# A change to a kernel

A Trainium2 kernel in raw Bass. Each change is traced through the code before it is run; then its result is given, and at the end why.

## The inputs

From the reference program:

~~~python
D_MODEL = 1024
BATCH = 1
SEQ = 1024
DEPTH = 1
DEC_BATCH = 8
DEC_SEQ = 8
PAST_LEN = 1024
PAGE_SIZE = 128
N_HEADS = 8
HEAD_DIM = 64
V_DIM = 2 * HEAD_DIM
QK_WIDTH = N_HEADS * 2 * HEAD_DIM
ATTN_WIDTH = N_HEADS * V_DIM
POOL_WINDOWS = (2, 4, 8, 16)
N_POOL_GROUPS = len(POOL_WINDOWS)
POOL_WIDTH = 1024
POOL_GROUP = POOL_WIDTH // N_POOL_GROUPS
POOL_BUF = max(POOL_WINDOWS) - 1
D_FF = 2816
CONV_W = 3
FFN_BUF = CONV_W - 1
Q_BLOCK = 128
EPS = 1e-6
NEG = -1e30
IN_WIDTH = 2 * QK_WIDTH + ATTN_WIDTH + POOL_WIDTH + 2 * D_MODEL
SPLITS = (QK_WIDTH, 2 * QK_WIDTH, 2 * QK_WIDTH + ATTN_WIDTH,
          2 * QK_WIDTH + ATTN_WIDTH + POOL_WIDTH,
          2 * QK_WIDTH + ATTN_WIDTH + POOL_WIDTH + D_MODEL)
kernel_name = "diffattn_pool_gated_hybrid_step"
~~~

The reference program's inputs, by name, type and shape:

~~~text
x_prompt: float32 [1, 1024, 1024]
x_sample: float32 [8, 8, 1024]
cache_k: float32 [1, 80, 128, 8, 128]
cache_v: float32 [1, 80, 128, 8, 128]
state_pool: float32 [1, 8, 15, 1024]
state_ffn_conv: float32 [1, 8, 2, 5632]
page_table: int32 [8, 8]
norm_mix: float32 [1, 1024]
w_in: float32 [1, 1024, 6144]
q_norm: float32 [1, 2, 64]
k_norm: float32 [1, 2, 64]
lambda_q1: float32 [1, 64]
lambda_k1: float32 [1, 64]
lambda_q2: float32 [1, 64]
lambda_k2: float32 [1, 64]
head_norm: float32 [1, 8, 128]
w_pool: float32 [1, 4, 256, 256]
pool_scale: float32 [1, 4, 256]
w_attn_branch: float32 [1, 1024, 1024]
w_pool_branch: float32 [1, 1024, 1024]
w_out: float32 [1, 1024, 1024]
norm_ffn: float32 [1, 1024]
w_up: float32 [1, 1024, 5632]
conv_w: float32 [1, 3, 5632]
conv_b: float32 [1, 5632]
w_down: float32 [1, 2816, 1024]
~~~

## The kernel

This version passes the check below. Parts that the changes do not touch are left out, as marked.

~~~python
from contextlib import ExitStack
import concourse.bass as bass
from concourse import mybir
F32 = mybir.dt.float32
F32R = mybir.dt.float32r
I32 = mybir.dt.int32
ALU = mybir.AluOpType
ACT = mybir.ActivationFunctionType
AX = mybir.AxisListType
P = 128
EPS = 1e-6
NEG = -1e30
# ... lines 13 to 19 left out
):
# ... lines 21 to 23 left out
    NB, NS = x_sample.shape[0], x_sample.shape[1]
    NSAMP = NB * NS
    TOK = SEQ + NSAMP
    QT = SEQ // P
    TT = QT + 1
    NH, VD = cache_k.shape[3], cache_k.shape[4]
    HD = VD // 2
    PAGE = cache_k.shape[2]
    NPG = page_table.shape[1]
    NPHYS = cache_k.shape[1]
    PASTK = NPG * PAGE
# ... lines 35 to 39 left out
    assert (D, SEQ, NH, VD, PAGE, NSAMP, QT) == (NH * VD, QT * P, 8, P, P, 64, 8)
# ... lines 41 to 43 left out
    def rows(t):
        return P if t < QT else NSAMP
# ... lines 46 to 78 left out
    qT_s = const("qT_s", [P, NH, NSAMP])
    kT_s = const("kT_s", [P, NH + 1, NSAMP])
# ... lines 81 to 115 left out
    pgt_at = X_END - fit(NB * NPG)
    assert r.at <= pgt_at
    pgt = at("pgt", [1, NB * NPG], I32, pgt_at)
# ... lines 119 to 124 left out
    with ctx:
        PS = ctx.enter_context(nc.psum_tensor("PS", [P, 8, 512], F32))
# ... lines 127 to 145 left out
        dve_step = sem("dve_step")
# ... lines 147 to 271 left out
        def pe_head(e, h, slot, proj):
            for s in range(TT):
# ... lines 274 to 288 left out
                def matmuls(between):
                    if proj:
                        pe_project(e, h + 1, 1 - slot, s, between)
                    else:
                        pe_chunk(e, s, between)
# ... lines 294 to 336 left out
        def act_evac_qk(e, n, slot, g, use, parts=(0, 1)):
            for part in parts:
                dst, dst_s = ((qT, qT_s), (kT, kT_s))[part]
                e.wait_ge(b7_full, use + part + 1)
                w = 3 * P if g < 2 else 2 * P + NSAMP
# ... lines 342 to 361 left out
        def act_head(e, h, slot, proj, split, stored):
            for s in range(TT):
# ... lines 364 to 372 left out
                def take_matmuls():
                    if proj:
                        act_evac_projection(e, h + 1, 1 - slot, s, stored)
                    else:
                        act_chunk(e, s)
# ... lines 378 to 449 left out
        def dve_sumsq_qk(e, step, n, slot, g):
# ... lines 451 to 453 left out
            e.tensor_reduce(ss[:, 0:12].rearrange("p (t c) -> p t c", t=3),
                            sq[:, :, :].rearrange("p t (c d) -> p t c d", d=HD), AX.X, ALU.add).then_inc(sumsq_qk, 1)
# ... lines 456 to 460 left out
        def dve_max(e, step, h, s):
# ... lines 462 to 464 left out
            step(e.tensor_tensor(diag, diag, causal[:, :].unsqueeze(1).to_broadcast([P, 2, P]), ALU.add))
            step(e.tensor_reduce(row_max[:, s % 2, :], scores_ps[:, :, 0:n], AX.X, ALU.max))
            e.tensor_scalar(negm[:, s % 2, :], row_max[:, s % 2, :], -SCALE, None, ALU.mult).then_inc(negm_ready, 1)
        def dve_probs(e, step, h, s):
# ... lines 469 to 474 left out
            e.scalar_tensor_tensor(out=E[b][:, 0, 0:n], in0=E[b][:, 1, 0:n], scalar=rden[:, b, 1:2],
                                   in1=E[b][:, 0, 0:n], op0=ALU.mult, op1=ALU.add).then_inc(p_ready, 1)
# ... lines 477 to 491 left out
        def dve_phase1(e, step):
            e.memset(sst[:, :, :], 1.0).then_inc(sst_set, 1)
            for slot in range(2):
                step(e.memset(raw[slot][NSAMP:P, QT, :], 0.0))
# ... lines 496 to 509 left out
            e.tensor_reduce(lam_s[:, 0:2], lam_v[:, 0:2, :], AX.X, ALU.add).then_inc(lam_step, 1)
            e.wait_ge(lam_step, 2)
            step(e.tensor_tensor(neglam[:, :], lam_s[:, 3:4], lam_s[:, 2:3], ALU.subtract))
            step(e.tensor_scalar(neglam[:, :], neglam[:, :], -LAMBDA_INIT, None, ALU.add))
# ... lines 514 to 519 left out
            step(e.tensor_scalar(lam_s[:, 0:1], neglam[:, :], -1.0, None, ALU.add))
            step(e.tensor_tensor(coef[:, :], coef[:, :], lam_s[:, 0:1], ALU.mult))
            step(e.tensor_scalar(coef[:, :], coef[:, :], 1.0, None, ALU.add))
# ... lines 523 to 531 left out
        def pool_rstd(e, step, dst, src, width, n):
            step(e.tensor_tensor(dst, src, inv_n[n][:, 0:width], ALU.mult))
            step(e.tensor_tensor(dst, dst, eps_t[0:dst.shape[0], 0:width], ALU.add))
# ... lines 535 to 566 left out
        def pool_constants(e, step):
# ... lines 568 to 577 left out
            for s in (kv_st[0], kv_st[1], o_st, os_st[0], os_st[1], st_st, os_full, os_copied, pt_free,
                      exp_done, pts_copied):
# ... lines 580 to 624 left out
        def sp_store_kv(e, h, slot):
            e.wait_ge(gained_qk, h * 3 + 3)
            for dst_p, dst_s, x in ((k_prompt, k_sample, 1), (v_prompt, v_sample, 2)):
                e.dma_start(dst_p[0, 0][:, bass.ds(h, 1), :].rearrange("(t p) a d -> p t (a d)", p=P),
                            raw[slot][:, 0:QT, x * VD:(x + 1) * VD]).then_inc(kv_st[slot], 16)
                e.dma_start(dst_s[0][:, :, bass.ds(h, 1), :].rearrange("b q a d -> (b q) (a d)"),
                            raw[slot][0:NSAMP, QT, x * VD:(x + 1) * VD]).then_inc(kv_st[slot], 16)
# ... lines 632 to 637 left out
            sp_load_x(e, 0)
            e.dma_start(gain_x[:, :], norm_mix[0:1, :].to_broadcast([P, D])).then_inc(gain_x_ld, 16)
            sp_load_w0(e, 0)
            sp_load_x(e, 1)
            sp_load_w0(e, 1)
            sp_load_w0(e, 2)
            sp_load_x(e, 2)
            for c in range(2):
                e.dma_start(gain_qk[:, c * HD:(c + 1) * HD], q_norm[0, c:c + 1, :].to_broadcast([P, HD])).then_inc(gain_ld, 16)
                e.dma_start(gain_qk[:, VD + c * HD:VD + (c + 1) * HD], k_norm[0, c:c + 1, :].to_broadcast([P, HD])).then_inc(gain_ld, 16)
            e.dma_start(pgt[:, :], page_table.rearrange("b n -> (b n)").rearrange("(a n) -> a n", a=1)
                        ).then_inc(pg_ld, 16)
            for t in range(3, TT):
                sp_load_x(e, t)
            e.wait_ge(w_tail, 3)
            sp_load_w(e, 1)
            e.wait_ge(sumsq_qk, 2)
            for i, v in enumerate((lambda_q1, lambda_q2, lambda_k1, lambda_k2)):
                e.dma_start(sq[:, 0, i * HD:(i + 1) * HD], v[0:1, :].to_broadcast([P, HD])).then_inc(lam_ld, 16)
            with e.Fori(0, NH // 2 - 1) as i:
                for slot in range(2):
                    e.wait_ge(w_tail, (i * 2 + slot) * 3 + 6)
                    sp_load_w(e, i * 2 + slot + 2)
                    sp_store_kv(e, i * 2 + slot, slot)
            fm_load(e, 0, gate_cols(0), lambda: e.wait_ge(w_tail, 3 * NH))
            sp_store_kv(e, NH - 2, 0)
            fm_load(e, 1, gate_cols(1))
            fm_load(e, 2, gate_cols(2))
        HALF_PG = NPG // 2
        STREAM = X0
        RING = STREAM + 5 * fit(KT, P)
        R3 = RING + 2 * fit(TOK)
        R2U = R3 + fit(KT, TOK)
        R2 = R2U + fit(KT, TOK)
        r = Region(RING, R3)
        k_pg = [r(f"k_pg{j}", [P, NH * VD]) for j in range(2)]
        r = Region(R2U, raw_at[1])
        assert R2U >= raw_at[0]
        k_pg += [r(f"k_pg{j}", [P, NH * VD]) for j in range(2, 4)]
        HG = NH // 2
        QG = 6 * NS
        q_blk = [r(f"q_blk{i}", [P, HG * 2 * QG]) for i in range(2)]
        r = Region(raw_at[1], pgt_at)
        v_pg = [r(f"v_pg{j}", [P, NH * VD]) for j in range(5)]
        ktp = [r(f"ktp{i}", [P, HG * PAGE]) for i in range(4)]
        es = [r(f"es{i}", [P, PASTK + PAGE]) for i in range(2)]
        s_new = r("s_new", [P, 2, NSAMP])
        window = r("window", [P, 2 * NSAMP])
        pts = [r(f"pts{i}", [P, NPG if i < 1 else 1, NH * NS]) for i in range(2)]
        v_new = r("v_new", [P, NH * VD])
        os_sb = [r(f"os_sb{i}", [P, 2 * VD]) for i in range(2)]
        pick_r = [r(f"pick_r{i}", [P, NH * NS]) for i in range(2)]
        smax = r("smax", [P, 2, 4])
        snm = r("snm", [P, 2, 1])
        sden = r("sden", [P, 2, 4])
        ga_ring = [r(f"ga_ring{i}", [P, TOK]) for i in range(2)]
        RK, RV = len(k_pg), len(v_pg)
        B_KT, B_S, B_PTS, B_OS = 0, 2, 6, 7
        B_NEW = B_PTS
        pg_ld = sem("pg_ld")
        k_ld = [sem(f"k_ld{j}") for j in range(RK)]
        v_ld = [sem(f"v_ld{j}") for j in range(RV)]
        ga_st = [sem(f"ga_st{i}") for i in range(2)]
        vn_ld = sem("vn_ld")
        qb_ready = sem("qb_ready")
        kt_full = sem("kt_full")
        kt_copied = sem("kt_copied")
        sc_half = sem("sc_half")
        sc_new = sem("sc_new")
        snm_ready = sem("snm_ready")
        es_done = sem("es_done")
        pick_done = sem("pick_done")
        pts_full = sem("pts_full")
        pts_copied = sem("pts_copied")
        v_used = sem("v_used")
        os_full = sem("os_full")
        os_copied = sem("os_copied")
        os_st = [sem(f"os_st{i}") for i in range(2)]
        KT_PER = 2 * NPG
        N_FP = 6
# ... lines 718 to 727 stand in the diff
        def gate_cols(n):
            return w_in_cols(COL_GP + n * P if n < N_FP else COL_GA + (n - N_FP) * P)
        def pe_chunk(e, p, between):
            n, c = divmod(p, NC)
            use = NH * TT + p
            if c == 0:
                e.wait_ge(fw_tail, n + 1)
            e.wait_ge(pj_free, use + 1)
            c0, cw = CHUNKS[c]
            for kt in range(KT):
                if kt in between:
                    between[kt]()
                for w, x, first, last in ((fw_hi, act_hi, True, False), (fw_hi, act_lo, False, False), (fw_lo, act_hi, False, True)):
                    ins = e.matmul(PS[:, PJ + use % 2, 0:cw], w[n % 2][:, kt, :], x[:, kt, c0:c0 + cw],
                                   start=first and kt == 0, stop=last and kt == KT - 1)
            ins.then_inc(pj_full, 1)
        def act_chunk(e, p):
            n, c = divmod(p, NC)
            use = NH * TT + p
            c0, cw = CHUNKS[c]
            if c == 0 and n > N_FP:
                act_spill(e, n - 1)
            if c == 0 and n >= N_FP + 2:
                e.wait_ge(ga_st[(n - N_FP) % 2], 16 * ((n - N_FP) // 2))
            e.wait_ge(pj_full, use + 1)
            dst = sig_p[:, n, c0:c0 + cw] if n < N_FP else ga_ring[(n - N_FP) % 2][:, c0:c0 + cw]
            e.activation(dst, PS[:, PJ + use % 2, 0:cw], ACT.Copy).then_inc(pj_free, 1)
            if c == NC - 1 and n + 2 <= N_U:
                fm_head(e, n + 2, n % 2)
        def act_spill(e, n):
            m = n - N_FP
            e.wait_ge(pj_free, 2 + NH * TT + NC * (n + 1))
            e.dma_start(ga_dram[:, m, :], ga_ring[m % 2][:, :]).then_inc(ga_st[m % 2], 16)
        def pool_chunk(e, p):
            n, c = divmod(p, NC)
            if c == NC - 1 and n + 2 <= N_U:
                fm_tail(e, n + 2, n % 2)
                e.wait_ge(fw_tail, n + 3)
        def sp_chunk(e, p):
            n, c = divmod(p, NC)
            if c == 0 and n >= 1 and n + 2 <= N_U:
                fm_load(e, n + 2, gate_cols(n + 2) if n + 2 < N_U else w_in_cols(COL_U))
        def phase1_over(e):
            e.wait_ge(b7_free, b_use(NH - 1, False, ("o", TT - 1)) + 1)
            e.wait_ge(o_st, NH * 16 + 1)
            for i in range(2):
                e.wait_ge(kv_st[i], NH // 2 * 64 + 1)
        def pe_key_page(e, b, j):
            g = b * NPG + j
            e.wait_ge(k_ld[g % RK], 16 * (g // RK + 1))
            for odd in range(2):
                idx = 2 * j + odd
                e.wait_ge(kt_copied, b * KT_PER + idx - 1 if idx else b * KT_PER)
                for q in range(HG):
                    h = 2 * q + odd
                    ins = e.transpose(PS[:, B_KT + odd, q * PAGE:(q + 1) * PAGE], k_pg[g % RK][:, h * VD:(h + 1) * VD], ident[:, :])
                ins.then_inc(kt_full, 1)
        def queries(b, h):
            return q_blk[b % 2][:, h // 2 * 2 * QG + h % 2 * 4 * NS:][:, 0:4 * NS]
        def pe_page_scores(e, b, j):
            if j == 0:
                e.wait_ge(qb_ready, b + 1)
                e.wait_ge(es_done, b)
            for odd in range(2):
                idx = 2 * j + odd
                e.wait_ge(kt_copied, b * KT_PER + idx + 1)
                for q in range(HG):
                    ins = e.matmul(PS[4 * NS * q:4 * NS * (q + 1), B_S + j // HALF_PG, j % HALF_PG * PAGE:(j % HALF_PG + 1) * PAGE],
                                   queries(b, 2 * q + odd), ktp[idx % 4][:, q * PAGE:(q + 1) * PAGE],
                                   start=odd == 0, stop=odd == 1)
                ins.then_inc(sc_half, 1)
        def pe_new_scores(e, b):
            for odd in range(2):
                for q in range(HG):
                    h = 2 * q + odd
                    ins = e.matmul(PS[4 * NS * q:4 * NS * (q + 1), B_NEW, 0:NSAMP], queries(b, h), kT_s[:, h, :],
                                   start=odd == 0, stop=odd == 1)
# ... lines 805 to 860 stand in the diff
        def act_key_page(e, b, j):
            for odd in range(2):
                idx = 2 * j + odd
                e.wait_ge(kt_full, b * KT_PER + idx + 1)
                if b * KT_PER + idx >= 4:
                    e.wait_ge(sc_half, b * KT_PER + idx - 3)
                e.activation(ktp[idx % 4][:, :], PS[:, B_KT + odd, :], ACT.Copy).then_inc(kt_copied, 1)
        def act_sample_exp(e, b):
            par = b % 2
            e.wait_ge(snm_ready, b + 1)
            e.activation(es[par][:, 0:PASTK], PS[:, B_S:B_S + 2, :].rearrange("p a b -> p (a b)"), ACT.Exp,
                         bias=snm[:, par, :], scale=SCALE, accum_out=sden[:, par, 0:1])
            e.activation(es[par][:, PASTK:PASTK + NSAMP], s_new[:, par, :], ACT.Exp,
                         bias=snm[:, par, :], scale=SCALE, accum_out=sden[:, par, 1:2]).then_inc(es_done, 1)
        def act_take_values(e, b):
            e.wait_ge(os_st[b % 2], b // 2 * (16 * NH) + 1)
            e.wait_ge(os_full, b + 2)
# ... lines 878 to 911 stand in the diff
            step(e.tensor_tensor(smax[:, par, 2:3], smax[:, par, 0:1], smax[:, par, 1:2], ALU.max))
            e.tensor_scalar(snm[:, par, :], smax[:, par, 2:3], -SCALE, None, ALU.mult).then_inc(snm_ready, 1)
            e.wait_ge(es_done, b + 1)
            step(e.tensor_tensor(sden[:, par, 2:3], sden[:, par, 0:1], sden[:, par, 1:2], ALU.add))
            step(e.reciprocal(sden[:, par, 3:4], sden[:, par, 2:3]))
# ... lines 917 to 926 stand in the diff
            step(e.tensor_copy(window[:, NSAMP - NS:NSAMP], new_mask[:, :]))
# ... lines 928 to 938 stand in the diff
                e.wait_ge(sc_half, (b - 1) * KT_PER)
            for c in range(2):
                dst = q_blk[b % 2][:, :].rearrange("p (g r x) -> p g r x", g=HG, r=2)
                src = qT_s[:, :, :].rearrange("p (g r) t -> p g r t", g=HG)
                ins = e.tensor_copy(dst[c * HD:(c + 1) * HD, :, :, c * NS:(c + 1) * NS],
                                    src[c * HD:(c + 1) * HD, :, :, b * NS:(b + 1) * NS])
                if c == 0:
                    step(ins)
            ins.then_inc(qb_ready, 1)
            e.wait_ge(qb_ready, b + 1)
        def pool_phase2(e, step):
            e.wait_ge(b7_free, b_use(NH - 2, True, ("o", TT - 1)) + 1)
            e.wait_ge(kv_st[0], NH // 2 * 64 + 1)
            for par in range(2):
                step(e.memset(q_blk[par][:, :], 0.0))
            e.wait_ge(b7_free, b_use(NH - 1, False, ("k", 2)) + 1)
            for b in range(2):
# ... lines 956 to 967 stand in the diff
                        ).then_inc(sems[g % len(ring)], 16)
        def sp_load_keys(e, g):
            if g >= RK:
                e.wait_ge(kt_full, 2 * (g - RK) + 2)
            sp_load_page(e, g, k_pg, k_ld, cache_k)
        def sp_load_values(e, g):
            if g >= RV:
                e.wait_ge(v_used, g - RV + 1)
            sp_load_page(e, g, v_pg, v_ld, cache_v)
        def sp_load_new_values(e):
            e.dma_start(v_new[0:NSAMP, :], v_sample[0].rearrange("b q h d -> (b q) (h d)")).then_inc(vn_ld, 16)
        def after_first(j):
            return not (isinstance(j, int) and j == 0)
        def sp_phase2(e):
            e.wait_ge(pg_ld, 16)
            e.wait_ge(pj_full, NH * TT)
            for g in range(2):
                sp_load_keys(e, g)
            sp_store_kv(e, NH - 1, 1)
            e.wait_ge(b7_free, b_use(NH - 2, True, ("o", TT - 1)) + 1)
            e.wait_ge(kv_st[0], NH // 2 * 64 + 1)
            for g in range(2, RK):
                sp_load_keys(e, g)
            for p in range(TT):
                sp_chunk(e, p)
            phase1_over(e)
# ... lines 994 to 1012 stand in the diff
        for i in range(2):
            fw_at.append(r.at)
            fw_hi.append(r(f"fw_hi{i}", [P, KT, P], F32R))
            fw_lo.append(r(f"fw_lo{i}", [P, KT, P], F32R))
        dT = at("dT", [P, KT, TOK], F32, R2)
        oT = at("oT", [P, KT, TOK], F32, R2)
        m_hi = at("m_hi", [P, KT, TOK], F32R, R2)
        sa_ring = [at(f"sa_ring{i}", [P, TOK], F32, RING + i * fit(TOK)) for i in range(2)]
        m_lo = at("m_lo", [P, KT, TOK], F32R, R2U)
        sig_p = at("sig_p", [P, KT, TOK], F32, R3)
        UE = BUF + SEQ + NB * (BUF + NS)
        r = Region(R2U, R2)
        u_ext = [r(f"u_ext{i}", [P, UE]) for i in range(2)]
        u_sum = [r(f"u_sum{i}", [P, UE]) for i in range(2)]
        u_col = [r(f"u_col{i}", [P, NSAMP + BUF]) for i in range(2)]
        sp_rows = r("sp_rows", [NB * BUF, D])
        u_rows = r("u_rows", [NSAMP + BUF, D])
        r = Region(R2U, R2)
        gain_rows = r("gain_rows", [2 * KT, P])
        conv_rows = [r(f"conv_rows{i}", [4 * FT, P]) for i in range(2)]
        ffn_rows = r("ffn_rows", [P, 6, P])
        r = Region(RING, R3)
        o_tile = r("o_tile", [P, D])
        o_sq = r("o_sq", [P, D])
        r = Region(late_at, R1)
        conv_c = r("conv_c", [P, 4, 2 * FT])
        ffn_pre = r("ffn_pre", [P, 6, 8, NB * 2])
        st_col = [r(f"st_col{i}", [P, 4, 2 + 2 * NB]) for i in range(2)]
        fw_ld = sem("fw_ld")
        fw_head = sem("fw_head")
        fw_tail = sem("fw_tail")
        fm_full = sem("fm_full")
        fm_free = sem("fm_free")
        prep_ld = sem("prep_ld")
        sp_ld = sem("sp_ld")
        prep_full = sem("prep_full")
        prep_done = sem("prep_done")
        zeros_set = sem("zeros_set")
        pre_full = sem("pre_full")
        pre_copied = sem("pre_copied")
        u_ready = sem("u_ready")
        d_done = sem("d_done")
        ucol_ready = sem("ucol_ready")
        ur_full = sem("ur_full")
        ur_copied = sem("ur_copied")
        ur_st = sem("ur_st")
        gp_done = sem("gp_done")
        d_head = sem("d_head")
        d_tail = sem("d_tail")
        po_head = sem("po_head")
        po_tail = sem("po_tail")
        o_ld = sem("o_ld")
        sumsq_o = sem("sumsq_o")
        rstd_o = sem("rstd_o")
        scaled_o = sem("scaled_o")
        o_tr = sem("o_tr")
        ot_done = sem("ot_done")
        o_head = sem("o_head")
        o_tail = sem("o_tail")
        sa_ld = [sem(f"sa_ld{i}") for i in range(2)]
        sa_done = sem("sa_done")
        m_sum = sem("m_sum")
        m_head = sem("m_head")
        m_tail = sem("m_tail")
        def phase2_over(e):
            e.wait_ge(os_full, NB + 1)
            for i in range(2):
                e.wait_ge(os_st[i], NB // 2 * NH * 16 + 1)
        def fm_done(e, n):
            e.wait_ge(fm_full, n + 3)
        def fm_parts(slot):
            b = 3 * slot
            return ((PS[:, b:b + 2, 0:CW], 0, 2 * CW), (PS[:, b + 2:b + 3, 0:TOK - 2 * CW], 2 * CW, TOK))
        def cols(tile, lo, hi):
            v = tile[:, lo:hi]
            return v.rearrange("p (a b) -> p a b", a=2 if lo == 0 else 1)
        def flat(tile, m):
            return tile[:, bass.ds(m, 1), :].rearrange("p a t -> p (a t)")
        def fm_load(e, n, src, also_wait=None):
            if not (isinstance(n, int) and n == 0):
# ... lines 1093 to 1145 left out
        def pe_phase3(e):
            e.wait_ge(prep_ld, PREP_LOADS * 16)
            e.wait_ge(os_copied, NB + 1)
# ... lines 1149 to 1158 left out
            def u_rows_transpose(m):
# ... lines 1160 to 1162 left out
                e.transpose(PS[0:NSAMP + BUF, 7, 0:P], u_col[m % 2][:, :], ident[:, :]).then_inc(ur_full, 1)
# ... lines 1164 to 1182 left out
            pe_o_transposes(e, 0, NSAMP)
# ... lines 1184 to 1281 left out
        def act_u_rows(e, m):
            e.wait_ge(ur_full, m + 1)
            e.activation(u_rows[:, m * P:(m + 1) * P], PS[0:NSAMP + BUF, 7, 0:P], ACT.Copy).then_inc(ur_copied, 1)
        def dve_pool_tile(e, step, m):
# ... lines 1286 to 1289 left out
            while sh < win:
                dst = u_sum[k % 2]
                a = 2 * sh - 1
                step(e.tensor_tensor(dst[:, a:UE], s[:, a:UE], s[:, a - sh:UE - sh], ALU.add))
# ... lines 1294 to 1305 left out
        def dve_normalize_o(e, step, idx, n_rows=P):
# ... lines 1307 to 1309 left out
            e.tensor_reduce(s, o_sq[0:n_rows, :].rearrange("p (h d) -> p h d", h=NH), AX.X,
                            ALU.add).then_inc(sumsq_o, 1)
# ... lines 1312 to 1320 left out
        def dve_phase3(e, step):
# ... lines 1322 to 1332 left out
            dve_normalize_o(e, step, 0, NSAMP)
# ... lines 1334 to 1345 left out
            dve_take_o(e, 0, NSAMP, SEQ)
# ... lines 1347 to 1364 left out
            def merge(m, slot, between=lambda kt: None):
# ... lines 1366 to 1374 left out
                e.tensor_tensor(sa[:, :], sa[:, :], flat(sig_p, m), ALU.add).then_inc(m_sum, 1)
# ... lines 1376 to 1388 left out
        def pool_phase3(e, step):
# ... lines 1390 to 1395 left out
            for m in range(KT):
# ... lines 1397 to 1402 left out
                e.tensor_copy(u_col[m % 2][:, 0:NSAMP].rearrange("p (b q) -> p b q", b=NB),
                              x[:, BUF + SEQ:UE].rearrange("p (b x) -> p b x", b=NB)[:, :, BUF:BUF + NS]
                              ).then_inc(ucol_ready, 1)
                e.tensor_copy(u_col[m % 2][:, NSAMP:NSAMP + BUF], x[:, SEQ:SEQ + BUF]).then_inc(ucol_ready, 1)
# ... lines 1407 to 1442 left out
        def sp_phase3(e):
            phase2_over(e)
            e.dma_start(sp_rows[:, :], state_pool[0].rearrange("b r n -> (b r) n")).then_inc(sp_ld, 16)
            e.dma_start(o_tile[0:NSAMP, :], o_dram[SEQ:TOK, :]).then_inc(o_ld, 16)
# ... lines 1447 to 1452 left out
            e.dma_start(pool_prompt[0, 0], u_rows[NSAMP:NSAMP + BUF, :]).then_inc(ur_st, 16)
# ... lines 1454 to 1562 left out
        def dve_phase4(e, step):
# ... lines 1564 to 1567 left out
            for t in range(TT):
                e.wait_ge(wo_full, t + 1)
                if t == QT:
                    e.memset(x1[NSAMP:P, t, :], 0.0)
                v = x1[0:rows(t), t, :].rearrange("p (a b) -> p a b", a=2)
                e.tensor_tensor(v, v, PS[0:rows(t), 2 * (t % 2):2 * (t % 2) + 2, :], ALU.add).then_inc(x1_done, 1)
# ... lines 1574 to 1600 left out
        f_hi = [r(f"f_hi{i}", [P, TOK + NSAMP], F32R) for i in range(4)]
# ... lines 1602 to 1638 left out
        def down_tile(u):
            i, half = divmod(u, 2)
# ... lines 1641 to 1693 left out
        def act_phase5(e):
# ... lines 1695 to 1729 left out
            e.activation(y_part[0:NSAMP, :], x1[NSAMP:P, QT, :], ACT.Copy).then_inc(y_upper, 1)
        def dve_conv(e, step, j, par, q):
# ... lines 1732 to 1740 left out
            step(e.tensor_scalar(c, ext[:, 2:FE], tap[2], tap[3], ALU.mult, ALU.add))
            step(e.scalar_tensor_tensor(out=c, in0=ext[:, 1:FE - 1], scalar=tap[1], in1=c, op0=ALU.mult, op1=ALU.add))
            e.scalar_tensor_tensor(out=c, in0=ext[:, 0:FC], scalar=tap[0], in1=c, op0=ALU.mult, op1=ALU.add
                                   ).then_inc(conv_done, 1)
        def dve_product(e, j, par, k):
# ... lines 1746 to 1751 left out
            e.tensor_tensor(f_hi[i][:, TOK:TOK + NSAMP].rearrange("p (b x) -> p b x", b=NB), samples(f_c[1], slice(0, NS)),
                            f_hi[i][:, SEQ:TOK].bitcast(F32).rearrange("p (b x) -> p b x", b=NB),
                            ALU.subtract).then_inc(f_tail, 1)
        def dve_down(e, j):
            for u, (what, t, half) in enumerate(down_uses(j)):
# ... lines 1757 to 1762 left out
                else:
                    v = x1[:, t, half * 512:(half + 1) * 512]
                    ins = e.tensor_tensor(v, v, PS[:, bank, :], ALU.add)
                ins.then_inc(dn_free, 1)
                if u == 5 and isinstance(j, int) and j == UNITS - 1:
                    e.wait_ge(y_upper, 1)
                    e.tensor_tensor(x1[0:NSAMP, QT, :], x1[0:NSAMP, QT, :], y_part[0:NSAMP, :], ALU.add).then_inc(y_added, 1)
# ... lines 1770 to 1857 left out
        def _(e):
            step = Step(e, dve_step)
# ... lines 1860 to 1875 left out
def kernel(**inputs):
# ... lines 1877 to 1891 left out
    for name in _INS:
        a = _np.ascontiguousarray(inputs[name])
        arrays[f"in_{name}_dram"] = a
        args.append(nc.dram_tensor(f"in_{name}_dram", a.shape, _mybir.dt.from_np(a.dtype), kind="ExternalInput").ap())
    for i, s in enumerate(outs):
        args.append(nc.dram_tensor(f"out_{i}_dram", s, _mybir.dt.float32, kind="ExternalOutput").ap())
# ... lines 1898 to 1900 left out
~~~

## The check

Each version is built for the chip and then run in the instruction-level simulator with its race detector on. The run must end, and the outputs must be finite and agree with the reference within bounds. A version can fail by a data race, a semaphore race, a deadlock, NaN or inf, wrong values, a read of memory that it has not written, or a refusal by the build. The simulator fills memory that was never written with NaN and refuses most reads of bytes that still belong to an earlier tile. The race detector takes semaphore waits and drains, with what follows from them, as order. Queue order serves between TensorE's matmuls and transposes, except in the row-tile case below; on another engine it does not order a compute instruction's write after an earlier compute instruction's read, whatever the distance. It also counts as data races, when nothing orders them, two engines on one PSUM bank and 32-partition quadrant, reads included; two matmuls from different row tiles of one tiling mode into one bank and quadrant; and two Pool instructions in which different Q7 cores both read or both write the same 16 partitions, the cores being counted from each operand's start partition. A wait on an engine's compute instruction covers its earlier compute instructions. Most reads of SBUF or PSUM bytes last written under another tensor's name are refused, padding included.

## Change 1, to the kernel above

~~~diff
--- before.py
+++ after.py
@@ -718,10 +718,9 @@
         N_FILL = N_FP + KT
         N_U, N_GP, N_PL, N_PB, N_AB, N_UP = N_FILL, N_FILL + KT, 3 * KT, 4 * KT, 5 * KT, 6 * KT
         NC = len(CHUNKS)
-        places = [(0, j) for j in (0, 2, 4, 6)]
-        for b in range(1, NB):
-            places += [(b, 1), (b, 3), (b, 5), (b, "v")]
-        places.append((NB, "v"))
+        V_LAG = 11
+        STEPS = NB * NPG + V_LAG
+        places = [1, 3, 5] + [b * NPG + j for b in range(1, NB) for j in (0, 2, 4, 6)] + [NB * NPG, NB * NPG + 2]
         CHUNK_AT = {place: TT + i for i, place in enumerate(places)}
         assert TT + len(places) == NC * N_FILL
         ga_dram = nc.dram_tensor("ga_scratch", [P, KT, TOK], F32, kind="Internal").ap()
@@ -805,56 +804,55 @@
             ins.then_inc(sc_new, 1)
         def pe_probs(e, b):
             e.wait_ge(pick_done, b + 1)
+            for j in range(NPG):
+                ins = e.matmul(PS[:, B_PTS, j * NH * NS:(j + 1) * NH * NS], es[b % 2][:, j * PAGE:(j + 1) * PAGE],
+                               pick_r[b % 2][:, :], start=True, stop=True)
+            ins.then_inc(pts_full, 1)
             e.wait_ge(os_copied, b + 1)
             if b == 0:
                 e.wait_ge(b7_free, b_use(NH - 1, False, ("o", TT - 1)) + 1)
             e.matmul(PS[:, B_OS, 2 * VD:2 * VD + NH * NS], es[b % 2][:, PASTK:PASTK + PAGE], pick_r[b % 2][:, :],
-                     start=True, stop=True)
-            for j in range(NPG):
-                ins = e.matmul(PS[:, B_PTS, j * NH * NS:(j + 1) * NH * NS], es[b % 2][:, j * PAGE:(j + 1) * PAGE],
-                               pick_r[b % 2][:, :], start=True, stop=True)
-            ins.then_inc(pts_full, 1)
-        def pe_values_of(e, b, pages):
-            for j in pages:
-                if j == 0:
-                    e.wait_ge(pts_copied, 2 * b + 3)
-                g = b * NPG + j
-                if j < NPG:
-                    e.wait_ge(v_ld[g % RV], 16 * (g // RV + 1))
-                else:
-                    e.wait_ge(vn_ld, 16)
-                v = v_pg[g % RV] if j < NPG else v_new
-                p = pts[0][:, j, :] if j < NPG else pts[1][:, 0, :]
-                for q in range(HG):
-                    ins = e.matmul(PS[4 * NS * q:4 * NS * q + 2 * NS, B_OS, 0:2 * VD],
-                                   p[:, 2 * NS * q:2 * NS * (q + 1)],
-                                   v[:, 2 * VD * q:2 * VD * (q + 1)], start=j == 0, stop=j == NPG)
-                if j < NPG:
-                    ins.then_inc(v_used, 1)
-                else:
-                    ins.then_inc(os_full, 1)
+                     start=True, stop=True).then_inc(pts_full, 1)
+        def pe_value_page(e, b, j):
+            if j == 0:
+                e.wait_ge(pts_copied, 2 * b + 3)
+            g = b * NPG + j
+            if j < NPG:
+                e.wait_ge(v_ld[g % RV], 16 * (g // RV + 1))
+            else:
+                e.wait_ge(vn_ld, 16)
+            v = v_pg[g % RV] if j < NPG else v_new
+            p = pts[0][:, j, :] if j < NPG else pts[1][:, 0, :]
+            for q in range(HG):
+                ins = e.matmul(PS[4 * NS * q:4 * NS * q + 2 * NS, B_OS, 0:2 * VD],
+                               p[:, 2 * NS * q:2 * NS * (q + 1)],
+                               v[:, 2 * VD * q:2 * VD * (q + 1)], start=j == 0, stop=j == NPG)
+            if j < NPG:
+                ins.then_inc(v_used, 1)
+            else:
+                ins.then_inc(os_full, 1)
+        def pages_at(step):
+            keys = divmod(step, NPG) if step < NB * NPG else None
+            scores = divmod(step - 1, NPG) if 1 <= step <= NB * NPG else None
+            values = divmod(step - V_LAG, NPG) if step >= V_LAG else None
+            return keys, scores, values
         def pe_phase2(e):
-            for b in range(NB + 1):
-                for j in range(NPG if b < NB else 0):
-                    if (b, j) in CHUNK_AT:
-                        pe_chunk(e, CHUNK_AT[b, j], {})
-                    pe_key_page(e, b, j)
-                    if b >= 1 and j == NPG - 1:
-                        pe_probs(e, b - 1)
-                    if j >= 1:
-                        pe_page_scores(e, b, j - 1)
-                if b < NB:
-                    pe_page_scores(e, b, NPG - 1)
-                else:
-                    pe_probs(e, b - 1)
-                if b >= 1:
-                    pe_values_of(e, b - 1, range(HALF_PG))
-                if b < NB:
-                    pe_new_scores(e, b)
-                if (b, "v") in CHUNK_AT:
-                    pe_chunk(e, CHUNK_AT[b, "v"], {})
-                if b >= 1:
-                    pe_values_of(e, b - 1, range(HALF_PG, NPG + 1))
+            for step in range(STEPS):
+                keys, scores, values = pages_at(step)
+                if keys:
+                    pe_key_page(e, *keys)
+                if scores:
+                    pe_page_scores(e, *scores)
+                if values:
+                    pe_value_page(e, *values)
+                    if values[1] == NPG - 1:
+                        pe_value_page(e, values[0], NPG)
+                if keys and keys[1] == NPG - 1:
+                    pe_new_scores(e, keys[0])
+                if step >= NPG and step % NPG == V_LAG % NPG - 1:
+                    pe_probs(e, (step - NPG) // NPG)
+                if step in CHUNK_AT:
+                    pe_chunk(e, CHUNK_AT[step], {})
         def act_store(e, b, par, h):
             e.dma_start(o_dram[bass.ds(SEQ + b * NS, NS), h * VD:(h + 1) * VD],
                         os_sb[par][h // 2 * 4 * NS + h % 2 * NS:, h % 2 * VD:(h % 2 + 1) * VD][0:NS, :]).then_inc(os_st[par], 16)
@@ -878,34 +876,33 @@
             e.activation(os_sb[b % 2][:, :], PS[:, B_OS, 0:2 * VD], ACT.Copy).then_inc(os_copied, 1)
         def act_phase2(e):
             e.wait_ge(o_st, NH * 16 + 1)
-            for b in range(NB + 1):
-                if b >= 2:
-                    e.wait_ge(os_copied, b)
-                for j in range(NPG if b < NB else 0):
-                    if (b, j) in CHUNK_AT:
-                        act_chunk(e, CHUNK_AT[b, j])
-                    act_key_page(e, b, j)
-                    if b >= 2:
-                        act_store(e, b - 2, b % 2, j)
-                if b < NB:
-                    act_sample_exp(e, b)
-                if (b, "v") in CHUNK_AT:
-                    act_chunk(e, CHUNK_AT[b, "v"])
-                if b >= 1:
-                    act_take_values(e, b - 1)
+            for step in range(STEPS):
+                keys, scores, values = pages_at(step)
+                if keys:
+                    act_key_page(e, *keys)
+                if scores and scores[1] == NPG - 1:
+                    act_sample_exp(e, scores[0])
+                if values and values[1] == NPG - 1:
+                    act_take_values(e, values[0])
+                if values and values[0] >= 1 and values[1] < 4:
+                    if values[1] == 0:
+                        e.wait_ge(os_copied, values[0] + 1)
+                    for h in range(2 * values[1], 2 * values[1] + 2):
+                        act_store(e, values[0] - 1, (values[0] - 1) % 2, h)
+                if step in CHUNK_AT:
+                    act_chunk(e, CHUNK_AT[step])
             act_spill(e, N_FILL - 1)
             e.wait_ge(os_copied, NB + 1)
-            for b in (NB - 2, NB - 1):
-                for h in range(NH):
-                    act_store(e, b, b % 2, h)
+            for h in range(NH):
+                act_store(e, NB - 1, (NB - 1) % 2, h)
         def dve_keys(e, step, b):
             par = b % 2
+            e.wait_ge(sc_new, b + 1)
+            e.tensor_tensor(s_new[:, par, :], PS[:, B_NEW, 0:NSAMP], window[:, NSAMP - NS - b * NS:2 * NSAMP - NS - b * NS],
+                            ALU.add).then_inc(dve_step, 1)
             e.wait_ge(sc_half, b * KT_PER + KT_PER)
             e.tensor_reduce(smax[:, par, 0:1], PS[:, B_S:B_S + 2, :].rearrange("p a b -> p (a b)"), AX.X,
                             ALU.max).then_inc(dve_step, 1)
-            e.wait_ge(sc_new, b + 1)
-            e.tensor_tensor(s_new[:, par, :], PS[:, B_NEW, 0:NSAMP], window[:, NSAMP - NS - b * NS:2 * NSAMP - NS - b * NS],
-                            ALU.add).then_inc(dve_step, 1)
             step.n = step.n + 2
             e.wait_ge(dve_step, step.n)
             step(e.tensor_reduce(smax[:, par, 1:2], s_new[:, par, :], AX.X, ALU.max))
@@ -917,10 +914,11 @@
             step(e.tensor_tensor(sden[:, par, 3:4], sden[:, par, 3:4], coef[:, :], ALU.mult))
             e.tensor_scalar(pick_r[par][:, :], pick[:, 0:NH * NS], sden[:, par, 3:4], None, ALU.mult).then_inc(pick_done, 1)
         def dve_pages(e, b):
-            e.wait_ge(pts_full, b + 1)
+            e.wait_ge(pts_full, 2 * b + 1)
             e.wait_ge(os_full, b + 1)
+            e.tensor_copy(pts[0][:, :, :].rearrange("p a b -> p (a b)"), PS[:, B_PTS, :]).then_inc(pts_copied, 1)
+            e.wait_ge(pts_full, 2 * b + 2)
             e.tensor_copy(pts[1][:, 0, :], PS[:, B_OS, 2 * VD:2 * VD + NH * NS]).then_inc(pts_copied, 1)
-            e.tensor_copy(pts[0][:, :, :].rearrange("p a b -> p (a b)"), PS[:, B_PTS, :]).then_inc(pts_copied, 1)
         def dve_phase2(e, step):
             e.wait_ge(kt_full, 1)
             step(e.memset(window[:, :], NEG))
@@ -928,11 +926,9 @@
             for i in range(2):
                 step(e.memset(es[i][:, PASTK + NSAMP:PASTK + PAGE], 0.0))
             step(e.memset(v_new[NSAMP:P, :], 0.0))
-            for b in range(NB + 1):
-                if b >= 1:
-                    dve_pages(e, b - 1)
-                if b < NB:
-                    dve_keys(e, step, b)
+            for b in range(NB):
+                dve_keys(e, step, b)
+                dve_pages(e, b)
         def pool_queries(e, step, b):
             if b >= 2:
                 e.wait_ge(sc_new, b - 1)
@@ -956,12 +952,12 @@
                 pool_queries(e, step, b)
             for p in range(TT):
                 pool_chunk(e, p)
-            for b in range(NB + 1):
-                if 2 <= b + 1 < NB:
+            for s in range(STEPS):
+                b, j = divmod(s, NPG)
+                if j == 1 and 2 <= b + 1 < NB:
                     pool_queries(e, step, b + 1)
-                for place in (*range(NPG), "v"):
-                    if (b, place) in CHUNK_AT:
-                        pool_chunk(e, CHUNK_AT[b, place])
+                if s in CHUNK_AT:
+                    pool_chunk(e, CHUNK_AT[s])
         def sp_load_page(e, g, ring, sems, cache):
             page = e.value_load(pgt[0:1, g:g + 1], min_val=0, max_val=NPHYS - 1)
             e.dma_start(ring[g % len(ring)][:, :], cache[0, bass.ds(page, 1)].rearrange("a p h d -> (a p) (h d)")
@@ -994,19 +990,15 @@
             for g in range(RV):
                 sp_load_values(e, g)
             sp_load_new_values(e)
-            for b in range(NB + 1):
-                for j in range(NPG if b < NB else 0):
-                    if (b, j) in CHUNK_AT:
-                        sp_chunk(e, CHUNK_AT[b, j])
-                    if b * NPG + j + RK < NB * NPG:
-                        sp_load_keys(e, b * NPG + j + RK)
-                if (b, "v") in CHUNK_AT:
-                    sp_chunk(e, CHUNK_AT[b, "v"])
-                if b == NB:
+            for step in range(STEPS):
+                if step + RK < NB * NPG:
+                    sp_load_keys(e, step + RK)
+                if step == NB * NPG:
                     sp_prefetch_phase3(e)
-                for j in range(NPG if b >= 1 else 0):
-                    if (b - 1) * NPG + j + RV < NB * NPG:
-                        sp_load_values(e, (b - 1) * NPG + j + RV)
+                if step >= V_LAG and step - V_LAG + RV < NB * NPG:
+                    sp_load_values(e, step - V_LAG + RV)
+                if step in CHUNK_AT:
+                    sp_chunk(e, CHUNK_AT[step])
         r = Region(STREAM, RING)
         fw_raw = r("fw_raw", [P, KT, P])
         fw_hi, fw_lo, fw_at = [], [], []
~~~

### Trace

1. Hunks in order.
- Constants: `V_LAG = 11`, `STEPS = NB * NPG + V_LAG`, and a new `places` list keyed by step.
- PE: `pe_probs` writes bank 6 (`B_PTS`) first, then bank 7 (`B_OS`) columns 256:320, with two `pts_full` increments. `pe_value_page` replaces the page loop. `pages_at` is new, and `pe_phase2` becomes one step loop.
- ACT: one step loop; stores of `os_sb` go two per step.
- DVE: in `dve_keys` the `sc_new` read of bank 6 comes before the `sc_half` reduce. `dve_pages` waits `pts_full` at 2b+1 and 2b+2. The loop is now keys(b), pages(b).
- Pool: a step loop with `pool_queries` at j == 1.
- SP: a step loop for `k_pg` and `v_pg` loads and chunks.

2. Constants. NB = 8 (`DEC_BATCH`), NPG = 1024/128 = 8, NS = 8, NH = 8, TT = 9, N_FILL = 6 + 8 = 14. The old list held 4 + 28 + 1 = 33 places and passed the assert, so NC * 14 = 42 and NC = 3. The new list holds 3 + 28 + 2 = 33, so the assert holds. STEPS = 64 + 11 = 75, steps 0 to 74. The places end at 64 and 66, inside the range, so every chunk is issued on each engine.

3. `pages_at`. Step 0: keys (0,0). Step 8: keys (1,0), scores (0,7). Step 11: values (0,0). Step 64: no keys, scores (7,7), values (6,5). Step 74: values divmod(63, 8) = (7,7), followed by page 8, the new values. Each page is taken once.

4. Bank 6 holds both new scores and probabilities. `pe_new_scores(b)` is at step 8b+7, `pe_probs(b)` at step 8b+10. `e.wait_ge(pick_done, b + 1)` comes after DVE's read of bank 6 in `dve_keys(b)`. Can new scores of b+1 (step 8b+15) overwrite probabilities not yet copied? Values (b,0) at step 8b+11 wait `pts_copied` at 2b+3. That semaphore is in the Pool preset list and starts at 1 on the evidence of the old thresholds, so 2b+3 covers both copies of b. Closed.

5. Bank 7. Values (b-1,7) and (b-1,8) fall at step 8(b-1)+18 = 8b+10, before `pe_probs(b)` in the same step. The matmul into columns 256:320 waits `e.wait_ge(os_copied, b + 1)`, which covers ACT's `act_take_values(b - 1)`. ACT issues that at its own step 8b+10 and needs only `os_full` b+1 and old stores. DVE reads these columns only after `pts_full` 2b+2. Closed.

6. `dve_pages(b)` overwrites `pts[0]` and `pts[1]`. `e.wait_ge(os_full, b + 1)`, with its preset of 1, proves values of b-1 finished on PE. Closed.

7. DVE order. keys(b) needs `sc_new` b+1 (step 8b+7) and `sc_half` 16b+16 (step 8b+8), and pages(b-1) before it needs `pts_full` 2b from step 8b+2. No cycle. PE scores (b+1,0) at step 8b+9 wait `es_done` b+1, which ACT gives at its step 8b+8 from `snm_ready`; DVE raises that from scores already issued. Closed.

8. `es[b % 2]` and `pick_r` reuse. ACT writes `es` for b after `snm_ready` b+1, raised after DVE passed pages(b-2), which waited both `pts_full` increments of b-2. So PE's reads of b-2 are complete. `s_new[par]` is rewritten after DVE waited `es_done` for b-2. Closed.

9. ACT stores. For values[0] = 1..7 the steps with values[1] = 0..3 store heads 0..7 of rows 0..6, and the tail stores row 7. Each `os_st` gets 4 * 8 * 16 = 512 plus the preset. Taking row b waits `b // 2 * 128 + 1`; row b-2 was stored from step 8(b-1)+11 on, before step 8b+18. Closed.

10. SP. At step s, `sp_load_keys(s + 4)` waits `kt_full` 2s+2, given by key page s. `sp_load_values(s - 6)` waits `v_used` s-10, given by value page s-11. Last value load: step 69, g = 63. The body of `sp_prefetch_phase3` is left out; its place before the last value loads is as before.

11. Pool. `pool_queries(b+1)` at step 8b+1 waits `sc_half` 16b, given at step 8b. PE needs the queries at step 8b+9. For b = 1 the chunk at step 8 stands in front of it and is ordinary refill work. Closed on the printed lines.

12. How many times does PE call `pe_probs`? The guard is `if step >= NPG and step % NPG == V_LAG % NPG - 1`, that is step ≥ 8 and step % 8 == 2. The steps are 10, 18, 26, 34, 42, 50, 58, 66 and 74, since 74 - 72 = 2 and 74 lies in `range(75)`. The argument is (step - 8) // 8: step 10 gives 0, 66 gives 7, 74 gives 66 // 8 = 8. That is nine calls for eight rows.

13. `pe_probs(e, 8)` starts with `e.wait_ge(pick_done, 9)`. The only printed increment of `pick_done` is the last line of `dve_keys`, run by `for b in range(NB)`, so 8 times. Might a preset supply the ninth? `pick_done` is not in the printed preset list, and its first wait, for 1, guards the first write of `pick_r[0]`. DVE leaves its loop after pages(7) and has no ninth row. Python indexing raises nothing for b = 8, as `es[0]` and `pick_r[0]` exist. The upper bound that old `pe_phase2` got from its b loop is absent from the guard.

14. Consequence. At step 74 PE issues values (7,7) and (7,8), which complete and raise `os_full` to 9. It then waits for `pick_done` 9. `pe_phase3` follows on the same queue and never starts, so the other engines stop on PE's later increments.

15. Weighing. Races on banks 6 and 7 and buffer reuse closed in steps 4 to 8. The ninth `pe_probs` is certain on every schedule, and nothing printed fails earlier. The forecast is a hang, with PE waiting for a `pick_done` value of 9 when the total is 8.

Verdict before the run: it deadlocks (chance of passing: 3 in 100).

### Result

The version deadlocked.

~~~text
DeadlockException: Deadlock detected!
simulate(): machine quiescent with 48 timeline(s) still parked — deadlock:
  core 0 I-12754: parked on SemWait { wait: SyncWait { sync_type: semaphore, id: 161, ant_name: Some("pick_done"), wait_mode: sem_ge_imm, wait_value: Some(9), wait_reg: None }, receive_overhead_ns: 29 }
  core 0 I-2324: parked on SemWait { wait: SyncWait { sync_type: semaphore, id: 171, ant_name: Some("fw_tail"), wait_mode: sem_ge_imm, wait_value: Some(16), wait_reg: None }, receive_overhead_ns: 0 }
  core 0 I-3135: parked on SemWait { wait: SyncWait { sync_type: semaphore, id: 176, ant_name: Some("prep_full"), wait_mode: sem_ge_imm, wait_value: Some(1), wait_reg: None }, receive_overhead_ns: 35 }
[cut]
~~~

## Trying a fix

Steps 12 to 14 found this: the parked wait on `pick_done` for 9 is the ninth `pe_probs`, at step 74. The waits on `fw_tail` 16 and `prep_full` 1 belong to other timelines, and the list is cut. The guard needs its upper bound back.

~~~diff
--- before.py
+++ after.py
@@ -850,5 +850,5 @@
                 if keys and keys[1] == NPG - 1:
                     pe_new_scores(e, keys[0])
-                if step >= NPG and step % NPG == V_LAG % NPG - 1:
+                if NPG <= step < (NB + 1) * NPG and step % NPG == V_LAG % NPG - 1:
                     pe_probs(e, (step - NPG) // NPG)
                 if step in CHUNK_AT:
~~~

With the bound at 72, the calls fall at steps 10 to 66, rows 0 to 7, so `pick_done` 8 is the last value awaited. No other count or space changes. The risk is what the hang hid: the left-out phase 3, the earlier place of `sp_prefetch_phase3` among the value loads, and the parked wait for `fw_tail` 16, whose origin is not fully shown. The printed waits close, so a pass is more likely than not. Chance of passing: 72 in 100.

The patched version passed the check.

The run confirms that eight calls suffice and that the hang hid no second fault in the simulator; the patched version was not run on a chip. It does not show which engine waited on `fw_tail` or why, since those lines are left out. The patch cures the fault: it drops only the call for a row that does not exist, adds no order, and gives up no overlap and no part of the change.

## Why change 1 failed

The rule is that a wait above every value its semaphore reaches never ends. The count comes from the code and the parked wait from the message. A chip would hang too (not run): the Trainium skill's page on debugging hangs names unsatisfiable semaphore waits as a cause.

Before the change, `pe_probs(e, b - 1)` stood under a loop over `range(NB + 1)`, so its argument ended at 7.

The trace in hindsight. The forecast was right; steps 12 and 13 decided it. One side remark was false: step 11 calls the Pool chunk at step 8 refill work, but that chunk is p = 12, so n = 4 and c = 0, and `pool_chunk` acts only at `c == NC - 1`, so it does nothing there. The step also leaves out places where Pool does refill in front of its queries: for example, the chunks at steps 24 and 48 are p = 20 and 32, both with c = 2, and stand before `pool_queries` for rows 4 and 7. The body of `fm_tail` is left out, so the printed lines do not close those two places; the patched version kept them and passed. Step 10 is loose where it says that the place of `sp_prefetch_phase3` before the last value loads is as before. It still precedes the last of them, but six (g = 58 to 63) now follow it, where three (61 to 63) did. Step 13's doubt about a preset on `pick_done` is settled by the result, since 9 was never reached. Step 4 inferred the preset value of 1 from old thresholds, step 10 rested on the left-out body of `sp_prefetch_phase3`, and step 14 on the unprinted order of the phases on PE. The patched version keeps those accesses, and it passed with no race reported.

To carry over. When nested row loops are flattened into one step loop with a lag, list every step at which each modulo guard fires, the drain steps at the end included, and compare the number of calls with the increments that their first wait needs.
